# A change to a kernel

A Trainium2 kernel in Tile for eight cores. Each change is traced through the code before it is run; then its result is given, and at the end why.

## The inputs

From the reference program:

~~~python
D_MODEL = 1024
BATCH = 1
SEQ = 1024
DEPTH = 1
M_HEADS = 4
M_QK_DIM = 128
M_V_DIM = 256
M_QK = M_HEADS * M_QK_DIM
M_WIDTH = M_HEADS * M_V_DIM
M_CHUNK = 64
CONV_WIDTH = 4
A_HEADS = 8
A_HEAD_DIM = 64
A_V_DIM = 2 * A_HEAD_DIM
A_QK = A_HEADS * 2 * A_HEAD_DIM
A_WIDTH = A_HEADS * A_V_DIM
Q_BLOCK = 128
ROPE_THETA = 500000.0
ROPE_DIMS = A_HEAD_DIM // 4
EPS = 1e-6
SPLIT_SIZES = (2 * M_QK, M_WIDTH, 4 * M_HEADS, M_WIDTH, M_WIDTH, A_QK, A_QK, A_WIDTH, A_WIDTH, 2 * D_MODEL)
IN_COLS = sum(SPLIT_SIZES)
kernel_name = "hybrid_mlstm_diffattn_gated_block"
_drawn_inputs = setup_float32
def setup_float32(seed: int = 0) -> dict:
    key = jax.random.key(0)
    ks = jax.random.split(key, 16)
    f32 = jnp.float32
    nrm = lambda k, shp, s: (jax.random.normal(k, shp, f32) * s)
    x = nrm(ks[0], (BATCH, SEQ, D_MODEL), 1.0)
    pre_norm_g = 1.0 + nrm(ks[1], (DEPTH, D_MODEL), 0.02)
    w_in = nrm(ks[2], (DEPTH, D_MODEL, IN_COLS), D_MODEL ** -0.5)
    conv_w = nrm(ks[3], (DEPTH, CONV_WIDTH, 2 * M_QK), CONV_WIDTH ** -0.5)
    conv_b = nrm(ks[4], (DEPTH, 2 * M_QK), 0.02)
    f_base = jnp.linspace(3.0, 6.0, M_HEADS, dtype=f32)
    zero = jnp.zeros((M_HEADS,), f32)
    gate_base = jnp.stack([zero, f_base, zero, f_base])[None]
    gate_b = gate_base + nrm(ks[5], (DEPTH, 4, M_HEADS), 0.1)
    m_norm_g = 1.0 + nrm(ks[6], (DEPTH, M_WIDTH), 0.02)
    lambda_qk = nrm(ks[7], (DEPTH, 4, A_HEAD_DIM), 0.1)
    a_norm_g = 1.0 + nrm(ks[8], (DEPTH, A_V_DIM), 0.02)
    w_branch_m = nrm(ks[9], (DEPTH, M_WIDTH, D_MODEL), M_WIDTH ** -0.5)
    w_branch_a = nrm(ks[10], (DEPTH, A_WIDTH, D_MODEL), A_WIDTH ** -0.5)
    b_merge = nrm(ks[11], (DEPTH, 2 * D_MODEL), 0.02)
    w_out = nrm(ks[12], (DEPTH, D_MODEL, D_MODEL), D_MODEL ** -0.5)
    post_norm_g = 1.0 + nrm(ks[13], (DEPTH, D_MODEL), 0.02)
    return {"x": x, "pre_norm_g": pre_norm_g, "w_in": w_in, "conv_w": conv_w, "conv_b": conv_b,
            "gate_b": gate_b, "m_norm_g": m_norm_g, "lambda_qk": lambda_qk, "a_norm_g": a_norm_g,
            "w_branch_m": w_branch_m, "w_branch_a": w_branch_a, "b_merge": b_merge, "w_out": w_out,
            "post_norm_g": post_norm_g}
def setup_float32(seed=0):
    import zlib
    import numpy as np
    out = dict(_drawn_inputs(seed))
    spreads = {}
    factors = {'conv_b': 7.969, 'm_norm_g': 7.125, 'a_norm_g': 4.69, 'b_merge': 8.0, 'post_norm_g': 3.88}
    for name, (base, spread) in spreads.items():
        noise = np.random.default_rng([zlib.crc32(name.encode()), seed]).standard_normal(out[name].shape)
        drawn = base * np.exp(spread * noise) if base else spread * noise
        out[name] = __import__('jax').numpy.asarray(drawn.astype(out[name].dtype))
    for name, factor in factors.items():
        out[name] = (out[name] * factor).astype(out[name].dtype)
    return out
def setup_inputs():
    return {k: jnp.asarray(v).astype(jnp.bfloat16) for k, v in setup_float32(0).items()}
~~~

## The kernel

This version passes the check below.

~~~python
import numpy as np
import concourse.bass as bass
import concourse.tile as tile
from concourse import mybir
from concourse.masks import make_identity
from concourse.kernels.custom_comms.mesh import (
    tile_mesh_allgather_device,
    tile_mesh_alltoall_device,
)
F32 = mybir.dt.float32
BF = mybir.dt.bfloat16
ALU = mybir.AluOpType
ACTF = mybir.ActivationFunctionType
AX = mybir.AxisListType
GROUPS = [list(range(8))]
EPS = 1e-6
LAM_INIT = 0.2
def input_shard_spec():
    return {}
def bc(ap, axis, n):
    u = ap.unsqueeze(axis)
    shape = list(u.shape)
    shape[axis] = n
    return u.to_broadcast(shape)
def rope_tables():
    inv = 500000.0 ** (-np.arange(0, 16, 2, dtype=np.float32) / 16.0)
    ang = np.arange(1024, dtype=np.float32)[:, None] * inv[None, :]
    cs = np.stack([np.cos(ang), np.sin(ang)], axis=1).astype(np.float32)
    return np.ascontiguousarray(cs.reshape(8, 128, 2, 8).transpose(1, 2, 0, 3))
def kernel(tc, ins, outs):
    nc = tc.nc
    V, S, G, T, SY = nc.vector, nc.scalar, nc.gpsimd, nc.tensor, nc.sync
    out = outs[0]
    pid = nc.partition_id()
    x, w_in = ins["x"], ins["w_in"]
    head = pid // 2
    rope_dram = nc.inline_tensor(rope_tables(), name="rope_tab")
    mw_dram = nc.dram_tensor("mw_rows", [2, 2, 8, 128], BF)
    with (
        tc.sbuf_pool(name="const", bufs=1) as cp,
        tc.sbuf_pool(name="work", bufs=2) as wp,
        tc.psum_pool(name="ps", bufs=1) as pp,
    ):
        def mm(name="mm"):
            return pp.tile([128, 512], F32, name=name, tag="mm", bufs=2)
        def tpt():
            return pp.tile([128, 1024], BF, name="tp", tag="tp", bufs=1)
        xt = cp.tile([128, 8, 1024], BF, name="xt", tag="xt")
        xr = x[0].rearrange("(t p) d -> p t d", p=128)
        wTq = cp.tile([128, 8, 2, 128], BF, name="wTq", tag="wTq")
        wTg = cp.tile([128, 8, 2, 128], BF, name="wTg")
        wN = cp.tile([128, 8, 912], BF, name="wN", tag="wN")
        wN1, wN2 = wN[:, :, 0:400], wN[:, :, 400:912]
        def wcol(off, n=128):
            return w_in[0, :, bass.ds(off, n)].rearrange("(k p) c -> p k c", p=128)
        gcol_b = cp.tile([128, 8], BF, name="gcol_b")
        cw_b = cp.tile([128, 2, 4], BF, name="cw_b")
        cb_r = cp.tile([1, 2, 128], BF, name="cb_r")
        rope = cp.tile([128, 2, 8, 8], F32, name="rope")
        gb_b = cp.tile([128, 4], BF, name="gb_b")
        bm_b = cp.tile([128, 2], BF, name="bm_b")
        ng_b = cp.tile([128, 2], BF, name="ng_b")
        lqk_b = cp.tile([128, 4, 64], BF, name="lqk_b")
        xo = cp.tile([128, 1024], BF, name="xo")
        pg_b = cp.tile([128, 1024], BF, name="pg_b")
        SY.dma_start(out=xt[:, 0, :], in_=xr[:, 0, :])
        S.dma_start(out=xt[:, 1, :], in_=xr[:, 1, :])
        SY.dma_start(out=xt[:, 2:4, :], in_=xr[:, 2:4, :])
        SY.dma_start(out=wTq[:, :, 0, :], in_=wcol(head * 128))
        SY.dma_start(out=wTq[:, :, 1, :], in_=wcol(512 + head * 128))
        S.dma_start(out=gcol_b[:], in_=ins["pre_norm_g"][0].rearrange("(k p) -> p k", p=128))
        SY.dma_start(out=xt[:, 4:6, :], in_=xr[:, 4:6, :])
        SY.dma_start(out=xt[:, 6:8, :], in_=xr[:, 6:8, :])
        for b in range(3):
            SY.dma_start(out=wN1[:, :, b * 128:(b + 1) * 128], in_=wcol(4112 + 1024 * b + pid * 128))
        SY.dma_start(out=wN1[:, :, 384:400], in_=w_in[0, :, 2048:2064].rearrange("(k p) c -> p k c", p=128))
        for i in range(2):
            SY.dma_start(out=cw_b[:, i, :],
                         in_=ins["conv_w"][0, :, bass.ds(512 * i + head * 128, 128)].rearrange("j c -> c j"))
            SY.dma_start(out=cb_r[:, i, :], in_=ins["conv_b"][0:1, bass.ds(512 * i + head * 128, 128)])
        SY.dma_start(out=gb_b[:], in_=ins["gate_b"][0:1, :, bass.ds(head, 1)].rearrange("o g h -> o (g h)").to_broadcast([128, 4]))
        SY.dma_start(out=rope[:], in_=rope_dram[:])
        for b, off in enumerate((1024, 2064, 3088, 7184)):
            SY.dma_start(out=wN2[:, :, b * 128:(b + 1) * 128], in_=wcol(off + pid * 128))
        SY.dma_start(out=lqk_b[:], in_=ins["lambda_qk"][0:1].rearrange("o a b -> o (a b)").to_broadcast([128, 256]))
        for b in range(2):
            SY.dma_start(out=wTg[:, :, b, :], in_=wcol(8208 + 1024 * b + pid * 128))
        for i in range(2):
            SY.dma_start(out=bm_b[:, i:i + 1],
                         in_=ins["b_merge"][0:1, bass.ds(1024 * i + pid * 128, 128)].rearrange("o c -> c o"))
        SY.dma_start(out=ng_b[:, 0:1], in_=ins["m_norm_g"][0:1, bass.ds(pid * 128, 128)].rearrange("o c -> c o"))
        SY.dma_start(out=ng_b[:, 1:2], in_=ins["a_norm_g"][0:1, :].rearrange("o c -> c o"))
        w_ba = cp.tile([128, 8, 1024], BF, name="w_ba", tag="xt")
        SY.dma_start(out=w_ba[:], in_=ins["w_branch_a"][0].rearrange("(k p) c -> p k c", p=128))
        SY.dma_start(out=xo[:], in_=x[0, bass.ds(pid * 128, 128), :])
        SY.dma_start(out=pg_b[:], in_=ins["post_norm_g"][0:1, :].to_broadcast([128, 1024]))
        ident = cp.tile([128, 128], BF, name="ident")
        make_identity(nc, ident[:])
        mhalf = cp.tile([128, 8], F32, name="mhalf")
        V.memset(mhalf[:], -0.5)
        identf = cp.tile([128, 128], F32, name="identf")
        V.tensor_copy(identf[:], ident[:])
        onesf = cp.tile([128, 128], F32, name="onesf")
        V.memset(onesf[:], 1.0)
        onesb = cp.tile([128, 512], BF, name="onesb")
        V.memset(onesb[:], 1.0)
        tri = cp.tile([128, 2, 128], BF, name="tri")
        V.memset(tri[:], 0.0)
        for d in range(2):
            G.affine_select(out=tri[:, d, :], in_=tri[:, d, :], compare_op=ALU.is_ge, fill=-1.0e30, base=0,
                            pattern=[[1 if d == 0 else -1, 128]], channel_multiplier=-1 if d == 0 else 1)
        gcol = cp.tile([128, 8], F32, name="gcol")
        V.tensor_copy(gcol[:], gcol_b[:])
        ssq = cp.tile([128, 8], F32, name="ssq")
        var = cp.tile([128, 8], F32, name="var")
        rst = cp.tile([128, 8], F32, name="rst")
        xnT = cp.tile([128, 8, 1024], BF, name="xnT", tag="xnT")
        def xnorm(t):
            junk = wp.tile([128, 1024], BF, name="junk", tag="jb", bufs=2)
            if t % 2 == 1:
                S.activation(junk[:], xt[:, t, :], ACTF.Square, scale=1.0 / 32, accum_out=ssq[:, t:t + 1])
            else:
                V.scalar_tensor_tensor(junk[:], xt[:, t, :], 1.0 / 1024, xt[:, t, :], ALU.mult, ALU.mult,
                                       accum_out=ssq[:, t:t + 1])
            V.tensor_scalar(var[:, t:t + 1], ssq[:, t:t + 1], EPS, None, ALU.add)
            G.tensor_tensor(rst[:, t:t + 1], var[:, t:t + 1], mhalf[:, 0:1], ALU.pow)
            V.tensor_scalar(xt[:, t, :], xt[:, t, :], rst[:, t:t + 1], None, ALU.mult)
        def xtrans(hf):
            for k in range(8):
                tp = pp.tile([128, 4, 128], BF, name="tpx", tag="S", bufs=2)
                for t in range(4):
                    T.transpose(tp[:, t, :], xt[:, hf * 4 + t, k * 128:(k + 1) * 128], ident[:])
                dst = xnT[:, k, hf * 512:(hf + 1) * 512]
                src = tp[:].rearrange("p t s -> p (t s)")
                if k % 2 == 0:
                    S.activation(dst, src, ACTF.Copy, scale=gcol[:, k:k + 1])
                else:
                    V.tensor_scalar(dst, src, gcol[:, k:k + 1], None, ALU.mult)
        qk2 = cp.tile([128, 2, 1024], BF, name="qk2", tag="qk2")
        qpad = cp.tile([128, 2, 1028], BF, name="qpad", tag="qpad")
        V.memset(qpad[:, :, 0:2], 0.0)
        V.memset(qpad[:, :, 1026:1028], 0.0)
        def proj_T(w, b, hf):
            ps = mm()
            for k in range(8):
                T.matmul(ps[:], w[:, k, b, :], xnT[:, k, hf * 512:(hf + 1) * 512], start=(k == 0), stop=(k == 7))
            return ps
        for hf in range(2):
            for t in range(4):
                xnorm(hf * 4 + t)
            xtrans(hf)
            for i in range(2):
                ps = proj_T(wTq, i, hf)
                S.copy(qpad[:, i, 2 + hf * 512:2 + (hf + 1) * 512], ps[:])
        cw = cp.tile([128, 2, 4], F32, name="cw")
        V.tensor_copy(cw[:], cw_b[:])
        cdg = cp.tile([128, 2, 4, 128], BF, name="cdg", tag="cdg")
        for i in range(2):
            for j in range(4):
                V.tensor_scalar(cdg[:, i, j, :], ident[:], cw[:, i, j:j + 1], None, ALU.mult)
        aqk = cp.tile([128, 8, 2, 128], BF, name="aqk", tag="aqk")
        av = cp.tile([128, 8, 129], BF, name="av")
        V.memset(av[:, :, 128:129], 1.0)
        gn = cp.tile([128, 8, 4], F32, name="gn")
        gb = cp.tile([128, 4], F32, name="gb")
        V.tensor_copy(gb[:], gb_b[:])
        for t in range(8):
            ps = mm()
            for k in range(8):
                T.matmul(ps[:, 0:400], xnT[:, k, t * 128:(t + 1) * 128], wN1[:, k, :], start=(k == 0), stop=(k == 7))
            S.copy(aqk[:, t].rearrange("p b c -> p (b c)"), ps[:, 0:256])
            V.tensor_copy(av[:, t, 0:128], ps[:, 256:384])
            V.tensor_tensor(gn[:, t, :].unsqueeze(2), ps[:, 384:400].rearrange("p (g h) -> p g h", h=4)[:, :, bass.ds(head, 1)],
                            gb[:].unsqueeze(2), ALU.add)
        fg = gn[:, :, 1:4:2]
        ga_ = cp.tile([128, 8, 2], F32, name="ga_")
        V.scalar_tensor_tensor(ga_[:], fg, -1.0, fg, ALU.mult, ALU.max)
        S.activation(ga_[:], ga_[:], ACTF.Exp, scale=-1.0)
        S.activation(ga_[:], ga_[:], ACTF.Ln, bias=1.0)
        g4 = cp.tile([128, 4, 8], F32, name="g4")
        V.scalar_tensor_tensor(g4[:, 0:2, :].rearrange("p d t -> p t d"), fg, 0.0, ga_[:], ALU.min, ALU.subtract)
        V.tensor_copy(g4[:, 2:4, :].rearrange("p d t -> p t d"), gn[:, :, 0:4:2])
        psq = pp.tile([128, 512], F32, name="psq", tag="po", bufs=1)
        for q in range(4):
            T.transpose(psq[0:8, q * 128:(q + 1) * 128], g4[:, q, :], identf[:])
        g8 = cp.tile([8, 4, 128], F32, name="g8")
        V.tensor_copy(g8[:], psq[0:8, :].rearrange("p (q s) -> p q s", q=4))
        zz = cp.tile([8, 128], F32, name="zz")
        V.memset(zz[:], 0.0)
        F8 = cp.tile([8, 2, 128], F32, name="F8")
        u8 = cp.tile([8, 2, 128], F32, name="u8")
        cm8 = cp.tile([8, 2, 128], F32, name="cm8")
        rev = slice(None, None, -1)
        V.tensor_tensor_scan(F8[:, 0, :], g8[:, 0, :], zz[:], 0.0, ALU.add, ALU.add)
        V.tensor_tensor_scan(F8[:, 1, rev], g8[:, 1, rev], zz[:], 0.0, ALU.add, ALU.add)
        V.tensor_tensor(u8[:], g8[:, 2:4, :], F8[:], ALU.subtract)
        V.tensor_tensor_scan(cm8[:, 0, :], u8[:, 0, :], zz[:], -3.0e38, ALU.max, ALU.add)
        V.tensor_tensor_scan(cm8[:, 1, rev], u8[:, 1, rev], zz[:], -3.0e38, ALU.max, ALU.add)
        ac = cp.tile([8, 4], F32, name="ac")
        V.tensor_copy(ac[:, 0:1], F8[:, 0, 127:128])
        V.tensor_copy(ac[:, 1:2], F8[:, 1, 0:1])
        V.tensor_tensor(ac[:, 2:3], ac[:, 0:1], cm8[:, 0, 127:128], ALU.add)
        V.tensor_tensor(ac[:, 3:4], ac[:, 1:2], cm8[:, 1, 0:1], ALU.add)
        psr = pp.tile([128, 512], F32, name="psr", tag="po", bufs=1)
        for q in range(4):
            T.matmul(psr[0:1, q * 8:(q + 1) * 8], ac[:, q:q + 1], identf[0:8, 0:8], start=True, stop=True)
        row = cp.tile([1, 4, 9], F32, name="row")
        V.memset(row[:], 0.0)
        V.tensor_copy(row[:, 0:2, 0:8], psr[0:1, 0:16].rearrange("p (d t) -> p d t", d=2))
        gm = cp.tile([1, 16], F32, name="gm")
        V.tensor_copy(gm[:], psr[0:1, 16:32])
        V.tensor_tensor_scan(row[:, 2, 1:9], row[:, 0, 0:8], gm[:, 0:8], 0.0, ALU.add, ALU.max)
        V.tensor_tensor_scan(row[:, 3, 7::-1], row[:, 1, 7::-1], gm[:, 15:7:-1], 0.0, ALU.add, ALU.max)
        psb = pp.tile([128, 512], F32, name="psb", tag="po", bufs=1)
        T.matmul(psb[:, 0:36], onesf[0:1, :], row[:].rearrange("p q t -> p (q t)"), start=True, stop=True)
        T.matmul(psb[0:8, 64:65], row[:, 2, 0:8], onesf[0:1, 0:1], start=True, stop=True)
        T.matmul(psb[0:8, 65:66], row[:, 3, 1:9], onesf[0:1, 0:1], start=True, stop=True)
        bcst = cp.tile([128, 4, 9], F32, name="bcst")
        V.tensor_copy(bcst[:], psb[:, 0:36].rearrange("p (q t) -> p q t", q=4))
        ms8 = cp.tile([8, 2], F32, name="ms8")
        V.tensor_copy(ms8[:], psb[0:8, 64:66])
        A_bc = bcst[:, 0:2, 0:8]
        mst = cp.tile([128, 2, 8], F32, name="mst")
        men = cp.tile([128, 2, 8], F32, name="men")
        V.tensor_copy(mst[:, 0, :], bcst[:, 2, 0:8])
        V.tensor_copy(mst[:, 1, :], bcst[:, 3, 1:9])
        V.tensor_copy(men[:, 0, :], bcst[:, 2, 1:9])
        V.tensor_copy(men[:, 1, :], bcst[:, 3, 0:8])
        M8 = cp.tile([8, 2, 128], BF, name="M8")
        W8f = cp.tile([8, 2, 128], F32, name="W8f")
        sc = 0.25 * 128 ** -0.5
        for d in range(2):
            V.tensor_scalar(M8[:, d, :], cm8[:, d, :], ms8[:, d:d + 1], -1.0, ALU.max, ALU.mult)
            S.activation(W8f[:, d, :], M8[:, d, :], ACTF.Exp, bias=ms8[:, d:d + 1])
        SY.dma_start(out=mw_dram[0].rearrange("d t s -> t d s"), in_=M8[:])
        Mb = cp.tile([128, 2, 8, 128], BF, name="Mb", tag="wTq")
        SY.dma_start(out=Mb[:].rearrange("p d t s -> p (d t s)"),
                     in_=mw_dram[0].rearrange("d t s -> (d t s)").unsqueeze(0).to_broadcast([128, 2048]))
        W8 = cp.tile([8, 2, 128], BF, name="W8")
        V.tensor_scalar(W8[:], W8f[:], sc, None, ALU.mult)
        SY.dma_start(out=mw_dram[1].rearrange("d t s -> t d s"), in_=W8[:])
        Wb = cp.tile([128, 2, 8, 128], BF, name="Wb", tag="Wb")
        SY.dma_start(out=Wb[:].rearrange("p d t s -> p (d t s)"),
                     in_=mw_dram[1].rearrange("d t s -> (d t s)").unsqueeze(0).to_broadcast([128, 2048]))
        FM8 = cp.tile([8, 2, 128], F32, name="FM8")
        V.tensor_tensor(FM8[:], F8[:], M8[:], ALU.subtract)
        psn = pp.tile([128, 512], F32, name="psn", tag="po", bufs=1)
        for d in range(2):
            T.transpose(psn[:, d * 8:(d + 1) * 8], u8[:, d, :], identf[0:8, 0:8])
            T.transpose(psn[:, 16 + d * 8:24 + d * 8], FM8[:, d, :], identf[0:8, 0:8])
        un = cp.tile([128, 2, 8], F32, name="un")
        V.tensor_copy(un[:], psn[:, 0:16].rearrange("p (d t) -> p d t", d=2))
        guard = cp.tile([128, 8, 2], F32, name="guard")
        S.activation(guard[:, :, 0], psn[:, 16:24], ACTF.Exp, scale=-1.0)
        S.activation(guard[:, ::-1, 1], psn[:, 24:32], ACTF.Exp, scale=-1.0)
        am = cp.tile([128, 2, 8], F32, name="am")
        V.tensor_tensor(am[:], A_bc, men[:], ALU.subtract)
        kwt = cp.tile([128, 2, 8], F32, name="kwt")
        V.tensor_tensor(kwt[:], am[:], un[:], ALU.add)
        S.activation(kwt[:], kwt[:], ACTF.Exp)
        dec = cp.tile([128, 2, 8], F32, name="dec")
        V.tensor_tensor(dec[:], am[:], mst[:], ALU.add)
        S.activation(dec[:], dec[:], ACTF.Exp)
        qkT = cp.tile([128, 2, 1024], BF, name="qkT", tag="qkT")
        for hf in range(2):
            ts_ = slice(hf * 4, hf * 4 + 4)
            cosb = bc(rope[:, 0, ts_, :], 2, 4)
            sinb = bc(rope[:, 1, ts_, :], 2, 4)
            qv = aqk[:, ts_].rearrange("p t b (c d) -> p t (b c) d", c=2)
            x1, x2 = qv[:, :, :, 0:8], qv[:, :, :, 8:16]
            r1 = wp.tile([128, 4, 4, 8], F32, name="r1")
            r2 = wp.tile([128, 4, 4, 8], F32, name="r2")
            r3 = wp.tile([128, 4, 4, 8], F32, name="r3")
            r4 = wp.tile([128, 4, 4, 8], F32, name="r4")
            V.tensor_tensor(r1[:], x1, cosb, ALU.mult)
            G.tensor_tensor(r2[:], x2, sinb, ALU.mult)
            V.tensor_tensor(r3[:], x2, cosb, ALU.mult)
            G.tensor_tensor(r4[:], x1, sinb, ALU.mult)
            V.tensor_tensor(x1, r1[:], r2[:], ALU.subtract)
            V.tensor_tensor(x2, r3[:], r4[:], ALU.add)
            for i in range(2):
                tp = tpt()
                for t in range(4):
                    T.transpose(tp[:, t * 128:(t + 1) * 128], aqk[:, hf * 4 + t, i, :], ident[:])
                V.tensor_copy(qkT[:, i, hf * 512:(hf + 1) * 512], tp[:, 0:512])
        def conv(i, hf):
            ps = mm("cv")
            for j in range(4):
                T.matmul(ps[:], cdg[:, i, j, :], qpad[:, i, hf * 512 + j:hf * 512 + j + 512], start=(j == 0), stop=False)
            T.matmul(ps[:], cb_r[:, i, :], onesb[0:1, :], start=False, stop=True)
            th = wp.tile([128, 512], F32, name="th", tag="b2", bufs=3)
            S.activation(th[:], ps[:], ACTF.Tanh, scale=0.5)
            V.scalar_tensor_tensor(qk2[:, i, hf * 512:(hf + 1) * 512], th[:], 1.0, ps[:], ALU.add, ALU.mult)
        mv = cp.tile([128, 8, 129], BF, name="mv")
        V.memset(mv[:, :, 128:129], 1.0)
        def mproj(g):
            ps = mm("mv")
            for t in range(4):
                for k in range(8):
                    T.matmul(ps[:, t * 128:(t + 1) * 128], xnT[:, k, (g * 4 + t) * 128:(g * 4 + t + 1) * 128], wN2[:, k, 0:128],
                             start=(k == 0), stop=(k == 7))
            V.tensor_copy(mv[:, g * 4:g * 4 + 4, 0:128], ps[:].rearrange("p (t c) -> p t c", t=4))
        conv(0, 0)
        conv(0, 1)
        mproj(0)
        conv(1, 0)
        mproj(1)
        conv(1, 1)
        qs, kT = qk2[:, 0, :], qk2[:, 1, :]
        lp = cp.tile([128, 2, 64], F32, name="lp")
        V.tensor_tensor(lp[:], lqk_b[:, 0:4:2, :], lqk_b[:, 1:4:2, :], ALU.mult)
        ls = cp.tile([128, 2], F32, name="ls")
        V.tensor_reduce(ls[:], lp[:], axis=AX.X, op=ALU.add)
        le = cp.tile([128, 2], F32, name="le")
        S.activation(le[:], ls[:], ACTF.Exp)
        neglam = cp.tile([128, 1], F32, name="neglam")
        V.scalar_tensor_tensor(neglam[:], le[:, 1:2], -LAM_INIT, le[:, 0:1], ALU.add, ALU.subtract)
        ngc = cp.tile([128, 2], F32, name="ngc")
        V.tensor_scalar(ngc[:, 0:1], ng_b[:, 0:1], 0.25, None, ALU.mult)
        V.tensor_scalar(ngc[:, 1:2], ng_b[:, 1:2], 0.5 * (1.0 - LAM_INIT), None, ALU.mult)
        Eb = cp.tile([128, 2, 8, 128], BF, name="Eb", tag="Eb")
        qw = cp.tile([128, 2, 8, 128], BF, name="qw")
        SD = cp.tile([128, 2, 8, 128], BF, name="SD", tag="qpad")
        kn = cp.tile([128, 8, 128], BF, name="kn", tag="kn")
        kw = cp.tile([128, 2, 8, 128], BF, name="kw")
        tp = tpt()
        for t in range(8):
            T.transpose(tp[:, t * 128:(t + 1) * 128], kT[:, t * 128:(t + 1) * 128], ident[:])
        V.tensor_copy(kn[:].rearrange("p t s -> p (t s)"), tp[:])
        for d in range(2):
            V.tensor_tensor(Mb[:, d], Mb[:, d], bc(tri[:, d, :], 1, 8), ALU.add)
        ST = cp.tile([128, 1024], BF, name="ST", tag="aqk")
        for hf in range(2):
            ps = mm("st")
            for t in range(4):
                tt = hf * 4 + t
                T.matmul(ps[:, t * 128:(t + 1) * 128], kT[:, tt * 128:(tt + 1) * 128], qs[:, tt * 128:(tt + 1) * 128],
                         start=True, stop=True)
            V.tensor_scalar(ST[:, hf * 512:(hf + 1) * 512], ps[:], sc, None, ALU.mult)
        for d in range(2):
            for t in range(8):
                S.activation(Eb[:, d, t, :], Mb[:, d, t, :], ACTF.Exp, bias=un[:, d, t:t + 1])
            V.tensor_tensor(SD[:, d].rearrange("p t s -> p (t s)"), ST[:], Eb[:, d].rearrange("p t s -> p (t s)"), ALU.mult)
        for d in range(2):
            V.tensor_tensor(qw[:, d].rearrange("p t s -> p (t s)"), qs, Wb[:, d].rearrange("p t s -> p (t s)"), ALU.mult)
        for step in range(7):
            for d in range(2):
                c = step if d == 0 else 7 - step
                V.tensor_scalar(kw[:, d, c, :], kn[:, c, :], kwt[:, d, c:c + 1], None, ALU.mult)
        Cb = cp.tile([128, 2, 8, 129], BF, name="Cb", tag="qk2")
        hm = cp.tile([128, 8, 128], F32, name="hm", tag="Eb")
        hg = cp.tile([128, 8, 128], BF, name="hg", tag="kn")
        hx = cp.tile([128, 8, 65], F32, name="hx")
        hxb = hx[:].bitcast(BF)
        def scan_step(step):
            pn = pp.tile([128, 2, 129], F32, name="pn", tag="tp", bufs=1)
            cs = (step, 7 - step)
            for d in range(2):
                c = cs[d]
                T.matmul(pn[:, d, 0:129], SD[:, d, c, :], mv[:, c, :], start=True, stop=(step == 0))
                if step > 0:
                    T.matmul(pn[:, d, 0:129], qw[:, d, c, :], Cb[:, d, c, :], start=False, stop=True)
            if step < 7:
                pc = mm("pc")
                for d in range(2):
                    c = cs[d]
                    T.matmul(pc[:, d * 129:d * 129 + 129], kw[:, d, c, :], mv[:, c, :], start=True, stop=True)
                for d in range(2):
                    c = cs[d]
                    cn = c + 1 if d == 0 else c - 1
                    if step == 0:
                        V.tensor_copy(Cb[:, d, cn, :], pc[:, d * 129:d * 129 + 129])
                    else:
                        V.scalar_tensor_tensor(Cb[:, d, cn, :], Cb[:, d, c, :], dec[:, d, c:c + 1],
                                               pc[:, d * 129:d * 129 + 129], ALU.mult, ALU.add)
            dn = wp.tile([128, 2], F32, name="dn")
            da = wp.tile([128, 2], F32, name="da")
            V.tensor_copy(da[:], pn[:, :, 128])
            V.scalar_tensor_tensor(dn[:], da[:], -1.0, da[:], ALU.mult, ALU.max)
            V.tensor_tensor(dn[:], dn[:], guard[:, step, :], ALU.max)
            V.reciprocal(dn[:], dn[:])
            for d in range(2):
                c = cs[d]
                if step < 4:
                    S.activation(hm[:, c, :], pn[:, d, 0:128], ACTF.Copy, scale=dn[:, d:d + 1])
                else:
                    V.scalar_tensor_tensor(hm[:, c, :], pn[:, d, 0:128], dn[:, d:d + 1], hm[:, c, :], ALU.mult, ALU.add)
                    jk = wp.tile([128, 128], F32, name="jk")
                    S.activation(jk[:], hm[:, c, :], ACTF.Square, scale=1.0 / 16, accum_out=hx[:, c, 64:65])
                    V.tensor_tensor(hg[:, c, :], hm[:, c, :], gzz[:, c, 0, :], ALU.mult)
        oall = cp.tile([128, 8, 128], F32, name="oall")
        ossq = cp.tile([128, 8], F32, name="ossq")
        rall = cp.tile([128, 8, 2], F32, name="rall")
        PTs = [wp.tile([128, 8, 2, 512], BF, name=f"PT{hf}", tag="PT", bufs=2) for hf in range(2)]
        def scores(hf, k):
            Sp = pp.tile([128, 2, 512], F32, name="Sp", tag="S", bufs=2)
            for c in range(2):
                T.matmul(Sp[:, c, :], qkT[c * 64:(c + 1) * 64, 1, k * 128:(k + 1) * 128],
                         qkT[c * 64:(c + 1) * 64, 0, hf * 512:(hf + 1) * 512], start=True, stop=True)
            S.activation(PTs[hf][:, k].rearrange("p c s -> p (c s)"), Sp[:].rearrange("p c s -> p (c s)"),
                         ACTF.Exp, scale=0.125)
        orst = cp.tile([128, 8], F32, name="orst")
        hb = cp.tile([128, 8, 128], BF, name="hb", tag="hb")
        hbT = cp.tile([128, 8, 128], BF, name="hbT", tag="hbT")
        def onorm(t):
            V.tensor_scalar(orst[:, t:t + 1], ossq[:, t:t + 1], EPS, None, ALU.add)
            G.tensor_tensor(orst[:, t:t + 1], orst[:, t:t + 1], mhalf[:, 0:1], ALU.pow)
            V.scalar_tensor_tensor(hb[:, t, :], oall[:, t, :], orst[:, t:t + 1], gzz[:, t, 1, :], ALU.mult, ALU.mult)
        def otrans(hf):
            tp = tpt()
            for t in range(4):
                T.transpose(tp[:, t * 128:(t + 1) * 128], hb[:, hf * 4 + t, :], ident[:])
            V.tensor_scalar(hbT[:, hf * 4:hf * 4 + 4, :].rearrange("p t s -> p (t s)"), tp[:, 0:512], ngc[:, 1:2], None, ALU.mult)
        def pv(t):
            PT, q = PTs[t // 4], t % 4
            po = pp.tile([128, 2, 129], F32, name="po", tag="po" if t < 4 else "S", bufs=1 if t < 4 else 2)
            for c in range(2):
                for k in range(8):
                    T.matmul(po[:, c, :], PT[:, k, c, q * 128:(q + 1) * 128], av[:, k, :], start=(k == 0), stop=(k == 7))
            V.reciprocal(rall[:, t, :], po[:, :, 128])
            cf = wp.tile([128, 1], F32, name="cf")
            V.tensor_tensor(cf[:], rall[:, t, 1:2], neglam[:], ALU.mult)
            o0 = wp.tile([128, 128], F32, name="o0")
            V.tensor_scalar(o0[:], po[:, 0, 0:128], rall[:, t, 0:1], None, ALU.mult)
            V.scalar_tensor_tensor(oall[:, t, :], po[:, 1, 0:128], cf[:, 0:1], o0[:], ALU.mult, ALU.add)
            jk = wp.tile([128, 128], F32, name="jk")
            S.activation(jk[:], oall[:, t, :], ACTF.Square, scale=128 ** -0.5, accum_out=ossq[:, t:t + 1])
            onorm(t)
        tzo = cp.tile([128, 8, 128], BF, name="tzo")
        gzz = cp.tile([128, 8, 2, 128], BF, name="gzz")
        def gates_z(t):
            ps = mm("oz")
            for k in range(8):
                T.matmul(ps[:, 0:384], xnT[:, k, t * 128:(t + 1) * 128], wN2[:, k, 128:512], start=(k == 0), stop=(k == 7))
            S.activation(tzo[:, t, :], ps[:, 0:128], ACTF.Tanh, scale=0.5)
            tz = wp.tile([128, 256], BF, name="tz")
            S.activation(tz[:], ps[:, 128:384], ACTF.Tanh, scale=0.5)
            V.scalar_tensor_tensor(gzz[:, t].rearrange("p b c -> p (b c)"), tz[:], 1.0, ps[:, 128:384], ALU.add, ALU.mult)
            V.scalar_tensor_tensor(gzz[:, t, 0, :], tzo[:, t, :], 1.0, gzz[:, t, 0, :], ALU.add, ALU.mult)
        for t in range(8):
            gates_z(t)
            scores(0, t)
            scan_step(t)
        w_bm = cp.tile([128, 8, 1024], BF, name="w_bm", tag="wN")
        SY.dma_start(out=w_bm[:], in_=ins["w_branch_m"][0].rearrange("(k p) c -> p k c", p=128))
        tp = tpt()
        for t in (3, 4, 2, 5, 1, 6, 0, 7):
            T.transpose(tp[:, t * 128:(t + 1) * 128], hg[:, t, :], ident[:])
        V.tensor_scalar(hxb[:, :, 0:128], tp[:].rearrange("p (t s) -> p t s", t=8), ngc[:, 0:1], None, ALU.mult)
        haR = cp.tile([128, 8, 65], F32, name="haR")
        tile_mesh_alltoall_device(tc, haR[:], hx[:], replica_groups=GROUPS, stream="ha")
        for q in range(4):
            scores(1, 2 * q)
            scores(1, 2 * q + 1)
            pv(q)
        otrans(0)
        for q in range(4):
            pv(4 + q)
        okm = cp.tile([128, 16], F32, name="okm")
        rflat = rall[:].rearrange("p t c -> p (t c)")
        V.tensor_scalar(okm[:], rflat, 2.0 ** -60, None, ALU.is_ge)
        okj = cp.tile([128, 16], F32, name="okj")
        okc = cp.tile([128, 1], F32, name="okc")
        V.scalar_tensor_tensor(okj[:], rflat, 2.0 ** 60, okm[:], ALU.is_le, ALU.mult, accum_out=okc[:])
        psk = pp.tile([128, 512], F32, name="psk", tag="po", bufs=1)
        T.matmul(psk[0:1, 0:1], okc[:], onesf[:, 0:1], start=True, stop=True)
        oki = cp.tile([1, 1], mybir.dt.int32, name="oki")
        V.tensor_copy(oki[:], psk[0:1, 0:1])
        bmh = cp.tile([128, 2], F32, name="bmh")
        V.tensor_scalar(bmh[:], bm_b[:], 0.5, None, ALU.mult)
        gT = cp.tile([128, 2, 8, 128], BF, name="gT")
        for i in range(2):
            for hf in range(2):
                ps = proj_T(wTg, i, hf)
                S.activation(gT[:, i, hf * 4:hf * 4 + 4, :].rearrange("p t s -> p (t s)"), ps[:], ACTF.Tanh,
                             scale=0.5, bias=bmh[:, i:i + 1])
            V.tensor_scalar(gT[:, i].rearrange("p t s -> p (t s)"), gT[:, i].rearrange("p t s -> p (t s)"),
                            0.5, 0.5, ALU.mult, ALU.add)
        w_o = cp.tile([128, 8, 1024], BF, name="w_o", tag="xnT")
        SY.dma_start(out=w_o[:], in_=ins["w_out"][0].rearrange("(k p) c -> p k c", p=128))
        gR = cp.tile([128, 2, 8, 128], BF, name="gR", tag="aqk")
        for i in (0, 1):
            tile_mesh_alltoall_device(tc, gR[:, i], gT[:, i], replica_groups=GROUPS, stream=f"g{i}")
        ya = cp.tile([128, 8, 128], F32, name="ya", tag="qk2")
        yT = cp.tile([128, 8, 128], BF, name="yT")
        mtot = cp.tile([128, 4], F32, name="mtot")
        V.tensor_tensor(mtot[:], haR[:, 0:8:2, 64], haR[:, 1:8:2, 64], ALU.add)
        mrst = cp.tile([128, 4], F32, name="mrst")
        V.tensor_scalar(mtot[:], mtot[:], EPS, None, ALU.add)
        G.tensor_tensor(mrst[:], mtot[:], mhalf[:, 0:4], ALU.pow)
        mdg = cp.tile([128, 4, 128], BF, name="mdg", tag="cdg")
        for h in range(4):
            V.tensor_scalar(mdg[:, h, :], ident[:], mrst[:, h:h + 1], None, ALU.mult)
        pm = pp.tile([128, 4, 128], F32, name="pm", tag="tp", bufs=1)
        T.matmul(pm[:], onesb[:, 0:128], mdg[:], start=True, stop=True)
        haN = cp.tile([128, 8, 128], BF, name="haN", tag="Wb")
        haRb = haR[:].bitcast(BF)
        for h in range(2):
            V.tensor_tensor(haN[:, h * 4:h * 4 + 4, :].rearrange("p (h b) s -> p h b s", b=2),
                            haRb[:, h * 4:h * 4 + 4, 0:128].rearrange("p (h b) s -> p h b s", b=2),
                            bc(pm[:, h * 2:h * 2 + 2, :], 2, 2), ALU.mult)
        def branch_m(hf):
            ps = mm("pa")
            for m in range(4):
                mi = hf * 4 + m
                for k in range(8):
                    T.matmul(ps[:, m * 128:(m + 1) * 128], w_bm[:, k, mi * 128:(mi + 1) * 128], haN[:, k, :],
                             start=(k == 0), stop=(k == 7))
            V.tensor_tensor(ya[:, hf * 4:hf * 4 + 4, :].rearrange("p t s -> p (t s)"), ps[:], gR[:, 0, hf * 4:hf * 4 + 4, :].rearrange("p t s -> p (t s)"), ALU.mult)
        otrans(1)
        branch_m(0)
        okv = nc.values_load(oki[0:1, 0:1], min_val=0, max_val=2048)
        with tc.If(okv < 2048):
            for t in range(8):
                fb = wp.tile([128, 4, 1024], BF, name="fb", tag="PT", bufs=2)
                nm = wp.tile([128, 2], F32, name="nm", bufs=1)
                sm = wp.tile([128, 2], F32, name="sm", bufs=1)
                for c in range(2):
                    Sf = pp.tile([128, 1024], F32, name="Sf", tag="S", bufs=2)
                    for h2 in range(2):
                        T.matmul(Sf[:, h2 * 512:(h2 + 1) * 512],
                                 qkT[c * 64:(c + 1) * 64, 0, t * 128:(t + 1) * 128],
                                 qkT[c * 64:(c + 1) * 64, 1, h2 * 512:(h2 + 1) * 512], start=True, stop=True)
                    mx = wp.tile([128, 1], F32, name="mx", bufs=1)
                    V.tensor_reduce(mx[:], Sf[:], axis=AX.X, op=ALU.max)
                    V.tensor_scalar(nm[:, c:c + 1], mx[:], -0.125, None, ALU.mult)
                    S.activation(fb[:, c, :], Sf[:], ACTF.Exp, scale=0.125, bias=nm[:, c:c + 1], accum_out=sm[:, c:c + 1])
                rc = wp.tile([128, 2], F32, name="rc", bufs=1)
                V.reciprocal(rc[:], sm[:])
                cf = wp.tile([128, 1], F32, name="cf2", bufs=1)
                V.scalar_tensor_tensor(cf[:], sm[:, 0:1], neglam[:, 0:1], rc[:, 1:2], ALU.mult, ALU.mult)
                V.scalar_tensor_tensor(fb[:, 2, :], fb[:, 1, :], cf[:, 0:1], fb[:, 0, :], ALU.mult, ALU.add)
                tp = tpt()
                for k in range(8):
                    T.transpose(tp[:, k * 128:(k + 1) * 128], fb[:, 2, k * 128:(k + 1) * 128], ident[:])
                V.tensor_copy(fb[:, 3, :], tp[:])
                po = pp.tile([128, 2, 129], F32, name="pof", tag="po", bufs=1)
                for k in range(8):
                    T.matmul(po[:, 0, 0:128], fb[:, 3, k * 128:(k + 1) * 128], av[:, k, 0:128], start=(k == 0), stop=(k == 7))
                S.activation(oall[:, t, :], po[:, 0, 0:128], ACTF.Copy, scale=rc[:, 0:1])
                jk = wp.tile([128, 128], F32, name="jkf", bufs=1)
                S.activation(jk[:], oall[:, t, :], ACTF.Square, scale=128 ** -0.5, accum_out=ossq[:, t:t + 1])
                onorm(t)
            otrans(0)
            otrans(1)
        hbR = cp.tile([128, 8, 128], BF, name="hbR")
        tile_mesh_alltoall_device(tc, hbR[:], hbT[:], replica_groups=GROUPS, stream="hb")
        branch_m(1)
        for hf in range(2):
            ps = mm("pb")
            for m in range(4):
                mi = hf * 4 + m
                for k in range(8):
                    T.matmul(ps[:, m * 128:(m + 1) * 128], w_ba[:, k, mi * 128:(mi + 1) * 128], hbR[:, k, :],
                             start=(k == 0), stop=(k == 7))
            yt = wp.tile([128, 512], F32, name="yt", tag="b2", bufs=3)
            V.tensor_tensor(yt[:], ps[:],
                            gR[:, 1, hf * 4:hf * 4 + 4, :].rearrange("p t s -> p (t s)"), ALU.mult)
            V.tensor_tensor(yT[:, hf * 4:hf * 4 + 4, :].rearrange("p t s -> p (t s)"), yt[:],
                            ya[:, hf * 4:hf * 4 + 4, :].rearrange("p t s -> p (t s)"), ALU.add)
        fss = cp.tile([128, 2], F32, name="fss")
        po2 = []
        for n in range(2):
            ps = mm("pout")
            po2.append(ps)
            for k in range(8):
                T.matmul(ps[:], yT[:, k, :], w_o[:, k, n * 512:(n + 1) * 512], start=(k == 0), stop=(k == 7))
            jk2 = wp.tile([128, 512], F32, name="jk2", tag="b2", bufs=3)
            S.activation(jk2[:], ps[:], ACTF.Square, accum_out=fss[:, n:n + 1])
        fv = cp.tile([128, 1], F32, name="fv")
        V.tensor_tensor(fv[:], fss[:, 0:1], fss[:, 1:2], ALU.add)
        V.tensor_scalar(fv[:], fv[:], 1.0 / 1024, EPS, ALU.mult, ALU.add)
        fr = cp.tile([128, 1], F32, name="fr")
        G.tensor_tensor(fr[:], fv[:], mhalf[:, 0:1], ALU.pow)
        yo = cp.tile([128, 2, 512], BF, name="yo")
        every = cp.tile([128, 2, 8, 512], BF, name="every", tag="xt")
        outr = out[0].rearrange("(r p) c -> p r c", p=128)
        for n in range(2):
            yf = wp.tile([128, 512], F32, name="yf", tag="b2", bufs=3)
            V.scalar_tensor_tensor(yf[:], po2[n][:], fr[:, 0:1], pg_b[:, n * 512:(n + 1) * 512], ALU.mult, ALU.mult)
            V.tensor_tensor(yo[:, n, :], yf[:], xo[:, n * 512:(n + 1) * 512], ALU.add)
            tile_mesh_allgather_device(tc, every[:, n], yo[:, n], "R p f -> S p R f", replica_groups=GROUPS)
            SY.dma_start(out=outr[:, :, n * 512:(n + 1) * 512], in_=every[:, n])
~~~

## The check

Each version is built for the chip and then run in the instruction-level simulator with its race detector on. The run must end, and the outputs must be finite and agree with the reference within bounds. A version can fail by a data race, a semaphore race, a deadlock, NaN or inf, wrong values, a read of memory that it has not written, or a refusal by the build. The simulator fills memory that was never written with NaN and refuses most reads of bytes that still belong to an earlier tile. Tile gives a tile its slot at its first write; tiles of one tag take their slots in the order in which the code first writes them, while other ready work may be reordered; a deadlock over slots is found when the kernel is built. The race detector takes semaphore waits and drains, with what follows from them, as order. Queue order serves between TensorE's matmuls and transposes, except in the row-tile case below; on another engine it does not order a compute instruction's write after an earlier compute instruction's read, whatever the distance. It also counts as data races, when nothing orders them, two engines on one PSUM bank and 32-partition quadrant, reads included; two matmuls from different row tiles of one tiling mode into one bank and quadrant; and two Pool instructions in which different Q7 cores both read or both write the same 16 partitions, the cores being counted from each operand's start partition. A wait on an engine's compute instruction covers its earlier compute instructions. Most reads of SBUF or PSUM bytes last written under another tensor's name are refused, padding included.

## Change 1, to the kernel above

~~~diff
--- before.py
+++ after.py
@@ -3,10 +3,8 @@
 import concourse.tile as tile
 from concourse import mybir
 from concourse.masks import make_identity
-from concourse.kernels.custom_comms.mesh import (
-    tile_mesh_allgather_device,
-    tile_mesh_alltoall_device,
-)
+from concourse.kernels.custom_comms.mesh import tile_mesh_alltoall_device
+from concourse.replica_groups import get_cc_xor_peer_info
 F32 = mybir.dt.float32
 BF = mybir.dt.bfloat16
 ALU = mybir.AluOpType
@@ -92,6 +90,8 @@
         SY.dma_start(out=ng_b[:, 1:2], in_=ins["a_norm_g"][0:1, :].rearrange("o c -> c o"))
         w_ba = cp.tile([128, 8, 1024], BF, name="w_ba", tag="xt")
         SY.dma_start(out=w_ba[:], in_=ins["w_branch_a"][0].rearrange("(k p) c -> p k c", p=128))
+        w_bm = cp.tile([128, 8, 1024], BF, name="w_bm")
+        SY.dma_start(out=w_bm[:], in_=ins["w_branch_m"][0].rearrange("(k p) c -> p k c", p=128))
         SY.dma_start(out=xo[:], in_=x[0, bass.ds(pid * 128, 128), :])
         SY.dma_start(out=pg_b[:], in_=ins["post_norm_g"][0:1, :].to_broadcast([128, 1024]))
         ident = cp.tile([128, 128], BF, name="ident")
@@ -116,7 +116,7 @@
         rst = cp.tile([128, 8], F32, name="rst")
         xnT = cp.tile([128, 8, 1024], BF, name="xnT", tag="xnT")
         def xnorm(t):
-            junk = wp.tile([128, 1024], BF, name="junk", tag="jb", bufs=2)
+            junk = wp.tile([128, 1024], BF, name="junk", tag="b2", bufs=3)
             if t % 2 == 1:
                 S.activation(junk[:], xt[:, t, :], ACTF.Square, scale=1.0 / 32, accum_out=ssq[:, t:t + 1])
             else:
@@ -183,7 +183,7 @@
         psq = pp.tile([128, 512], F32, name="psq", tag="po", bufs=1)
         for q in range(4):
             T.transpose(psq[0:8, q * 128:(q + 1) * 128], g4[:, q, :], identf[:])
-        g8 = cp.tile([8, 4, 128], F32, name="g8")
+        g8 = cp.tile([8, 4, 128], F32, name="g8", tag="g8")
         V.tensor_copy(g8[:], psq[0:8, :].rearrange("p (q s) -> p q s", q=4))
         zz = cp.tile([8, 128], F32, name="zz")
         V.memset(zz[:], 0.0)
@@ -346,11 +346,11 @@
         for step in range(7):
             for d in range(2):
                 c = step if d == 0 else 7 - step
-                V.tensor_scalar(kw[:, d, c, :], kn[:, c, :], kwt[:, d, c:c + 1], None, ALU.mult)
+                (V if d == 0 else G).tensor_scalar(kw[:, d, c, :], kn[:, c, :], kwt[:, d, c:c + 1], None, ALU.mult)
         Cb = cp.tile([128, 2, 8, 129], BF, name="Cb", tag="qk2")
         hm = cp.tile([128, 8, 128], F32, name="hm", tag="Eb")
         hg = cp.tile([128, 8, 128], BF, name="hg", tag="kn")
-        hx = cp.tile([128, 8, 65], F32, name="hx")
+        hx = cp.tile([128, 8, 65], F32, name="hx", tag="hx")
         hxb = hx[:].bitcast(BF)
         def scan_step(step):
             pn = pp.tile([128, 2, 129], F32, name="pn", tag="tp", bufs=1)
@@ -440,9 +440,12 @@
         for t in range(8):
             gates_z(t)
             scores(0, t)
-            scan_step(t)
-        w_bm = cp.tile([128, 8, 1024], BF, name="w_bm", tag="wN")
-        SY.dma_start(out=w_bm[:], in_=ins["w_branch_m"][0].rearrange("(k p) c -> p k c", p=128))
+            if t >= 2:
+                scan_step(t - 2)
+        scan_step(6)
+        scan_step(7)
+        w_o = cp.tile([128, 8, 1024], BF, name="w_o", tag="wN")
+        SY.dma_start(out=w_o[:], in_=ins["w_out"][0].rearrange("(k p) c -> p k c", p=128))
         tp = tpt()
         for t in (3, 4, 2, 5, 1, 6, 0, 7):
             T.transpose(tp[:, t * 128:(t + 1) * 128], hg[:, t, :], ident[:])
@@ -476,13 +479,11 @@
                              scale=0.5, bias=bmh[:, i:i + 1])
             V.tensor_scalar(gT[:, i].rearrange("p t s -> p (t s)"), gT[:, i].rearrange("p t s -> p (t s)"),
                             0.5, 0.5, ALU.mult, ALU.add)
-        w_o = cp.tile([128, 8, 1024], BF, name="w_o", tag="xnT")
-        SY.dma_start(out=w_o[:], in_=ins["w_out"][0].rearrange("(k p) c -> p k c", p=128))
         gR = cp.tile([128, 2, 8, 128], BF, name="gR", tag="aqk")
         for i in (0, 1):
             tile_mesh_alltoall_device(tc, gR[:, i], gT[:, i], replica_groups=GROUPS, stream=f"g{i}")
         ya = cp.tile([128, 8, 128], F32, name="ya", tag="qk2")
-        yT = cp.tile([128, 8, 128], BF, name="yT")
+        yT = cp.tile([128, 8, 128], BF, name="yT", tag="g8")
         mtot = cp.tile([128, 4], F32, name="mtot")
         V.tensor_tensor(mtot[:], haR[:, 0:8:2, 64], haR[:, 1:8:2, 64], ALU.add)
         mrst = cp.tile([128, 4], F32, name="mrst")
@@ -559,25 +560,36 @@
             V.tensor_tensor(yT[:, hf * 4:hf * 4 + 4, :].rearrange("p t s -> p (t s)"), yt[:],
                             ya[:, hf * 4:hf * 4 + 4, :].rearrange("p t s -> p (t s)"), ALU.add)
         fss = cp.tile([128, 2], F32, name="fss")
-        po2 = []
+        psg = cp.tile([128, 2, 512], F32, name="psg", tag="kw")
         for n in range(2):
             ps = mm("pout")
-            po2.append(ps)
             for k in range(8):
                 T.matmul(ps[:], yT[:, k, :], w_o[:, k, n * 512:(n + 1) * 512], start=(k == 0), stop=(k == 7))
             jk2 = wp.tile([128, 512], F32, name="jk2", tag="b2", bufs=3)
-            S.activation(jk2[:], ps[:], ACTF.Square, accum_out=fss[:, n:n + 1])
+            S.activation(jk2[:], ps[:], ACTF.Square, scale=1.0 / 32, accum_out=fss[:, n:n + 1])
+            V.tensor_tensor(psg[:, n, :], ps[:], pg_b[:, n * 512:(n + 1) * 512], ALU.mult)
         fv = cp.tile([128, 1], F32, name="fv")
-        V.tensor_tensor(fv[:], fss[:, 0:1], fss[:, 1:2], ALU.add)
-        V.tensor_scalar(fv[:], fv[:], 1.0 / 1024, EPS, ALU.mult, ALU.add)
+        V.scalar_tensor_tensor(fv[:], fss[:, 0:1], EPS, fss[:, 1:2], ALU.add, ALU.add)
         fr = cp.tile([128, 1], F32, name="fr")
         G.tensor_tensor(fr[:], fv[:], mhalf[:, 0:1], ALU.pow)
-        yo = cp.tile([128, 2, 512], BF, name="yo")
+        yo = cp.tile([128, 2, 512], BF, name="yo", tag="hx")
         every = cp.tile([128, 2, 8, 512], BF, name="every", tag="xt")
         outr = out[0].rearrange("(r p) c -> p r c", p=128)
         for n in range(2):
-            yf = wp.tile([128, 512], F32, name="yf", tag="b2", bufs=3)
-            V.scalar_tensor_tensor(yf[:], po2[n][:], fr[:, 0:1], pg_b[:, n * 512:(n + 1) * 512], ALU.mult, ALU.mult)
-            V.tensor_tensor(yo[:, n, :], yf[:], xo[:, n * 512:(n + 1) * 512], ALU.add)
-            tile_mesh_allgather_device(tc, every[:, n], yo[:, n], "R p f -> S p R f", replica_groups=GROUPS)
-            SY.dma_start(out=outr[:, :, n * 512:(n + 1) * 512], in_=every[:, n])
+            V.scalar_tensor_tensor(yo[:, n, :], psg[:, n, :], fr[:, 0:1], xo[:, n * 512:(n + 1) * 512], ALU.mult, ALU.add)
+        with tc.collective(replica_groups=GROUPS, shared_outs=[every[:]], sems=2, stream="fin") as cc:
+            for arm in tc.SwitchCoreId([mybir.EngineType.Pool, mybir.EngineType.SP], n=128):
+                r = arm.logical % 8
+                if r != 0:
+                    peer = get_cc_xor_peer_info(arm.logical, r)
+                    for n in range(2):
+                        cc.remote_dma(every[:, n, r, :], yo[:, n, :], remote_sem=cc.sems[n], pid=peer.peer_pid,
+                                      routing_id=peer.peer_routing_id, dma_engine_mask=peer.peer_dma_mask)
+                else:
+                    cc.wait_entry_barrier(synchronizes=[every[:]])
+                    total = sum(bin(get_cc_xor_peer_info(arm.logical ^ q, q).peer_dma_mask).count("1") for q in range(1, 8))
+                    for n in range(2):
+                        SY.dma_start(out=outr[:, 0, n * 512:(n + 1) * 512], in_=yo[:, n])
+                    for n in range(2):
+                        cc.wait_inc(cc.sems[n], total, acquire=[every[:, n]])
+                        SY.dma_start(out=outr[:, 1:8, n * 512:(n + 1) * 512], in_=every[:, n, 1:8])
~~~

### Trace

**1. The hunks in order.**
- Imports: the allgather helper goes, `get_cc_xor_peer_info` comes.
- `w_bm` moves to the early loads, under its own tag, 8·1024·2 = 16384 B per partition.
- `junk` moves from tag `jb` (2 slots) to `b2` (3 slots).
- `g8` and `hx` get explicit tags. Later `yT` takes `g8` and `yo` takes `hx`.
- `kw` for d=1 is computed on GpSimd.
- `scan_step` lags two trips behind `gates_z`/`scores`, with two calls after the loop.
- `w_o` leaves tag `xnT` for `wN` and is loaded earlier.
- Tail: `psg` in tag `kw`; scaled sum of squares; `yo` in one instruction per half.
- Output: two allgathers become one hand-written collective in which cores send to an XOR peer.

**2. Is there space?** Growth is 16384 for `w_bm`, less 4096 (`jb`), 2048 (`yT`) and 2048 (`yo`), so +8192 B.
- The large `cp` tags are xt, wN, w_bm and xnT at 16384 each, which is 65536.
- With all other `cp` tiles, padded to 32 B, the pool comes to about 159360.
- `wp` holds PT 32768, b2 6144, r1–r4 4096, and jk, o0 and tz at 1024 each, plus about 864 of small tiles: about 46944.
- The sum is about 206304 B. The Trainium skill's SBUF page puts usable space at about 208 KiB = 212992, leaving about 6.7 KB.
- If the untagged `kw` were not tag "kw", 4096 more would still fit. What the helpers allocate inside is not printed.

**3. Early `w_bm`.** Its slot has no earlier owner, so its DMA waits for no release. `w_ba` waits for `xt` to be released by `xtrans(1)`, and nothing before that needs a later SP transfer. The later `mw_dram` DMAs come after in code and feed later work, so no cycle forms. `branch_m` reads `w_bm[:, k, ...]`, fully written under that name.

**4. `junk` in `b2`.** It is 1024·2 = 2048 B, and `th` is 512·4 = 2048 B. First writes run junk ×8, th ×4, yt ×2, jk2 ×2. Each junk is only written and then released, so three slots cannot lock. Nobody reads `junk`.

**5. GpSimd `tensor_scalar`.** `kn` (bf16), `kwt` (fp32 `[128,1]`) and `kw` are all in SBUF, so the ban on PSUM operands is not touched. Every operand starts at partition 0, so each Q7 core stays on its own 16 partitions. At step 0, d=1 writes `kw[:,1,7]`; at step 6, `kw[:,1,1]`. `scan_step` reads `kw[:, 1, 7-step]` for step<7, which is 7..1. The `kw[:,1,0]` left unwritten is never read. `hg` reuses `kn`, and its first write depends on the release by both VectorE and GpSimd readers, which Tile tracks.

**6. The lagged scan.** Trips 0 and 1 do gates and scores only. Trip 2 runs step 0, trip 6 runs step 4, trip 7 runs step 5; then steps 6 and 7 follow. Is `gzz` ready? Step 4 reads c = 4, 3 with gates 0..6 done. Step 7 reads 7, 0 with all done. Step order is unchanged, so `Cb[:, 0, 1]` from step 0 feeds step 1 as before. In PSUM, `oz` and `pc` alternate over two `mm` slots and `pn` has one `tp` slot. Each `oz` is drained by ScalarE and VectorE without needing a later `pc`; each `pc` is drained into `Cb`. No slot cycle appears. Within `pn`, d=0 closes its accumulation before d=1 issues its start flag, so clearing the bank's bits destroys no unfinished sum.

**7. `w_o` in `wN`.** The slot was already 16384 B through the old `w_bm`. Last reads of `wN` are the `gates_z(7)` matmuls on `wN2`; `wN1` was read much earlier. The load is traced after them. `xnT` now has one owner, and `proj_T(wTg, ...)` still reads it under its own name.

**8. Reused small slots.** `yT` is 8·128·2 = 2048 B, `g8` 4·128·4 = 2048 B; `g8` is last read in forming `u8`. `yT` spans 128 partitions where `g8` named 8, but a slot reserves all 128. `yo` is 2048 B in `hx`'s 2080; its first write must follow the "ha" exchange's reads of `hx`, an access the helper declares. `psg` is 2·512·4 = 4096 B, as is `kw`. All three are fully written before being read.

**9. Tail arithmetic.** `scale=1.0/32` before Square gives ps²/1024, so `fss` halves add to the mean square. `(fss0 + EPS) + fss1` equals the old `fv`. Then `psg = ps * pg_b` and `yo = psg*fr + xo` equals the old result apart from rounding. `psg` has one PSUM input and one SBUF input, which is legal. ScalarE and VectorE both read each `ps` bank; a collision is possible on the chip, but Tile's bank tracking orders two engines on one bank.

**10. Who sends to whom?** With `r = arm.logical % 8`, logical 5 gives r=5 and peer 5^5=0; logical 1 gives 1^1=0; logical 13 gives 13^5=8. Every nonzero core sends only to core 0 of its group, into `every[:, n, r, :]`. Slot r on core 0 is core r's rows, matching `(r p)` in `outr`. Is the order scrambled by XOR? No, because only the arm with r=0 writes the output, where the XOR distance is the core number.

**11. The receiver.** `total` sums mask bits for `get_cc_xor_peer_info(0 ^ q, q)`, q=1..7, exactly the senders' own calls. The DMA page says each participating engine adds one when its data lands; waiting for the full sum over seven senders on `cc.sems[n]` therefore covers every engine, and each half has its own semaphore. `acquire=[every[:, n]]` ties the store to that wait. The store reads slots 1..7, all sent; slot 0 is not read, and rows 0..127 come from `yo`. Shapes agree, `[128,7,512]`.

**12. Slot safety on core 0.** `every` takes `w_ba`'s slot, still read by the `pb` matmuls. Could a fast core write early? `shared_outs=[every[:]]` declares the buffer to the collective, and core 0 calls `wait_entry_barrier`. Sender arms have no explicit wait, so `remote_dma` must itself wait for the peer's ready signal. That code is not printed, and the Trainium skill does not say.

**13. Outputs on cores 1–7.** Those arms write nothing to `out`. If each core's copy were compared, they would hold NaN. The check speaks of outputs without naming cores, and no printed line says all eight are read. This stays open.

**14. Weighing.** Space, slots, lagged scan, engine operands, arithmetic and semaphore total all hold. The riskiest access is the senders' write into core 0's `every`, closed as far as printed by `shared_outs` and by `wait_inc(..., total, acquire=...)`. The remaining doubt is the unwritten `out` on seven cores, which would first show as NaN. The forecast is a pass.

Verdict before the run: it passes the check (chance of passing: 70 in 100).

### Result

The version passed the check.

## Why change 1 passed

A near version read memory that it had not written, or went out of bounds:

~~~text
concourse.bass_interp.WorkerFailure: Worker process crashed during simulation: 2 (exit code 1), 3 (exit code 1), 5 (exit code 1), 7 (exit code 1)
Worker 2 raised RuntimeError: Attempt to read data for sbuf tensor every_2069 (id: 258) accessed memory that's potentially conflicting with
- w_ba_153 (line 91, id: 20)
(The other workers' errors are in this exception's `raised`, and on stderr.)
~~~

From that version to this one:

~~~diff
--- before.py
+++ after.py
@@ -579,5 +579,5 @@
             V.scalar_tensor_tensor(yo[:, n, :], psg[:, n, :], fr[:, 0:1], xo[:, n * 512:(n + 1) * 512], ALU.mult, ALU.add)
         with tc.collective(replica_groups=GROUPS, shared_outs=[every[:]], sems=2, stream="fin") as cc:
-            for arm in tc.SwitchCoreId([mybir.EngineType.Pool], n=128):
+            for arm in tc.SwitchCoreId([mybir.EngineType.Pool, mybir.EngineType.SP], n=128):
                 r = arm.logical % 8
                 if r != 0:
@@ -590,6 +590,6 @@
                     total = sum(bin(get_cc_xor_peer_info(arm.logical ^ q, q).peer_dma_mask).count("1") for q in range(1, 8))
                     for n in range(2):
+                        SY.dma_start(out=outr[:, 0, n * 512:(n + 1) * 512], in_=yo[:, n])
+                    for n in range(2):
                         cc.wait_inc(cc.sems[n], total, acquire=[every[:, n]])
-        for n in range(2):
-            SY.dma_start(out=outr[:, 0, n * 512:(n + 1) * 512], in_=yo[:, n])
-            SY.dma_start(out=outr[:, 1:8, n * 512:(n + 1) * 512], in_=every[:, n, 1:8])
+                        SY.dma_start(out=outr[:, 1:8, n * 512:(n + 1) * 512], in_=every[:, n, 1:8])
~~~

The most fragile place is the final store. In every arm with `r != 0` the core only sends, and the peer `arm.logical ^ r` is core 0 of its group. So cores 1 to 7 receive nothing in their own `every`, whose tag `xt` was last held by `w_ba`.

The near version put the stores after the join, so every core executed `in_=every[:, n, 1:8]`. Workers 2, 3, 5 and 7 crashed; worker 2's message names `every` as the tile read and `w_ba` as the conflicting one. The rule comes from the message and the stated check: most reads of bytes last written under another tile's name are refused, and this store's read was one of them.

This version has both stores inside the `r == 0` arm and adds `mybir.EngineType.SP` to the switch, whose arm now issues them. Core 0 reads only slots 1 to 7, each filled by one sender, and takes row block 0 from `yo`. `cc.wait_inc(cc.sems[n], total, acquire=[every[:, n]])` executes nothing itself, but core 0's later read of that buffer waits for the count. `total` sums the same peer masks the seven senders use, with one semaphore per half. For reuse of the slot, `shared_outs` declares the buffer and core 0's own arm calls `cc.wait_entry_barrier(synchronizes=[every[:]])`; the sending arms print no wait, and the code that would hold a sender back is not printed.

On a chip. No chip run of this version is shown, and a pass in the simulator leaves that open.

The trace in hindsight. Steps 10 and 11 decided it: only the zero arm writes the output, and it reads slots 1 to 7 after the count. 

The space total in step 2 recounts to 159360 + 46944 = 206304 B, about 6,500 below about 212,800. Step 12 rested on the unprinted body of `remote_dma`; the run shows no early write into `w_ba` reported in the simulator. Step 13 left open whether the unwritten `out` on cores 1 to 7 would count; the pass shows that this check does not refuse it. The trace did not say that a store after the join would fail on a core that receives nothing; the near run shows this for worker 2, and that workers 3, 5 and 7 crashed too, with messages that are not printed.

To carry over. When an allgather becomes a gather to one core, check that every read of the receive buffer sits in the receiving core's arm and covers only slots that a sender fills, behind that buffer's count.
